# Hymba layer with attention, pooling, feed-forward block and gated per-layer embedding

A Trainium2 kernel in Tile, and a series of changes to it. Each change is traced through the code, then its result is given.

The kernel normalises 1024 tokens of width 1024, projects them, and runs eight sigmoid attention heads beside four windowed pooling groups. A projection, a squared-ReLU feed-forward block and a gated embedding follow, each closed by a layer norm. Most fp32 matmul operands are split into a high and a low part, and `mm3` adds three products in a PSUM bank; the feed-forward block pairs its slices into groups and forms seven block products per group, with a plain last group. Tiles of one tag share a fixed number of slots, data dependencies follow the written order, and `tc.manual_schedule` names the engines whose order is kept as written in some phases. The `Stream` object `fill` spreads projection steps between attention tiles.

## The inputs

The reference program's inputs, by name, type and shape:

~~~text
x: float32 [1, 1024, 1024]
p: float32 [1, 1, 1024, 256]
emb_ln_g: float32 [1024]
emb_ln_b: float32 [1024]
w_in: float32 [1, 1024, 2048]
attn_out_g: float32 [1, 512]
w_pool: float32 [1, 4, 128, 128]
pool_scale: float32 [1, 512]
w_out: float32 [1, 1024, 1024]
ln1_g: float32 [1, 1024]
ln1_b: float32 [1, 1024]
w_up: float32 [1, 1024, 4096]
w_down: float32 [1, 4096, 1024]
ln2_g: float32 [1, 1024]
ln2_b: float32 [1, 1024]
w_ple: float32 [1, 256, 1024]
w_ple_gate: float32 [1, 1024, 1024]
ln3_g: float32 [1, 1024]
ln3_b: float32 [1, 1024]
~~~

## The kernel

This version passes the check below.

~~~python
from contextlib import ExitStack
import concourse.bass as bass
import concourse.tile as tile
from concourse import mybir
from concourse.masks import make_identity
from concourse._compat import with_exitstack
F32 = mybir.dt.float32
F32R = mybir.dt.float32r
AF = mybir.ActivationFunctionType
ALU = mybir.AluOpType
AX = mybir.AxisListType
PSUM = bass.MemoryType.PSUM
DRAM = bass.MemoryType.DRAM
P = 128
S = 1024
D = 1024
NT = S // P
NK = D // P
CH = 512
NH = 8
HD = 64
FF = 4096
NF = FF // P
WINDOWS = (2, 4, 8, 16)
PAD = 16
ALPHA = float(2 ** 0.25)
LN_EPS = 1e-5
RMS_EPS = 1e-6
@with_exitstack
def hymba_layer(ctx: ExitStack, tc: tile.TileContext, x, p, emb_g, emb_b, w_in, attn_g, w_pool,
                pool_scale, w_out, ln1_g, ln1_b, w_up, w_down, ln2_g, ln2_b, w_ple, w_gate,
                ln3_g, ln3_b, out):
    nc = tc.nc
    V, A, G, T = nc.vector, nc.scalar, nc.gpsimd, nc.tensor
    x, out, p = x[0], out[0], p[0, 0]
    w_in, w_pool, w_out, w_up, w_down = w_in[0], w_pool[0], w_out[0], w_up[0], w_down[0]
    w_ple, w_gate = w_ple[0], w_gate[0]
    const = ctx.enter_context(tc.tile_pool(name="const", bufs=1))
    small = ctx.enter_context(tc.tile_pool(name="small", bufs=4))
    sb = ctx.enter_context(tc.tile_pool(name="sb", bufs=1))
    pspool = ctx.enter_context(tc.tile_pool(name="ps", bufs=1, space=PSUM))
    dram = ctx.enter_context(tc.tile_pool(name="dram", bufs=1, space=DRAM))
    BUFS = {"X": 16, "K": 13, "V": 4, "ra": 4, "at": 4, "VS": 2, "DG": 1, "wr": 2, "wt": 4}
    def slot(tag, name, dt=F32):
        return sb.tile([P, 1024], dt, name=name, tag=tag, bufs=BUFS[tag])
    def bank(tag, name="bk"):
        return pspool.tile([P, CH], F32, name=name, tag=tag, bufs=2)
    def split(src, h, l, eng=None):
        A.copy(out=h, in_=src)
        (eng or V).tensor_tensor(out=l, in0=src, in1=h.bitcast(F32), op=ALU.subtract)
    def mm3(ps, lh, ll, rh, rl, start, stop):
        T.matmul(ps, lhsT=lh, rhs=rh, start=start, stop=False)
        T.matmul(ps, lhsT=lh, rhs=rl, start=False, stop=False)
        T.matmul(ps, lhsT=ll, rhs=rh, start=False, stop=stop)
    def load(dst, src):
        nc.sync.dma_start(out=dst, in_=src)
    def load_split(src, h, l, shape=None, eng=None):
        raw = slot("wr", "wraw")
        load(raw.rearrange(*shape[:1], **shape[1]) if shape else raw, src)
        split(raw, h, l, eng)
    def load_rows(tag, vec, name):
        t = slot(tag, name)
        load(t, vec.unsqueeze(0).broadcast_to([P, D]))
        return t
    def col_block(w, c0):
        h, l = slot("wt", "wh", F32R), slot("wt", "wl", F32R)
        sh = ("p (k c) -> p k c", dict(c=P))
        load_split(w[:, c0:c0 + P].rearrange("(k p) c -> p k c", p=P), h, l, sh)
        return h.rearrange(sh[0], **sh[1]), l.rearrange(sh[0], **sh[1])
    def layer_norm(src, dst, g, b, tag="", st=None, done=None):
        if st is None:
            st = small.tile([P, 2, 6], F32, name="st", tag="st" + tag)
            for n in range(2):
                V.bn_stats(out=st[:, n, :], in_=src[:, n * CH:(n + 1) * CH])
        mv = small.tile([P, 2], F32, name="mv", tag="mv" + tag)
        V.bn_aggr(out=mv, in_=st)
        var = small.tile([P, 1], F32, name="var", tag="var" + tag)
        V.tensor_scalar_add(out=var, in0=mv[:, 1:2], scalar1=LN_EPS)
        rs = small.tile([P, 1], F32, name="rs", tag="rs" + tag)
        G.tensor_tensor(out=rs, in0=var, in1=mhalf[:, 0:1], op=ALU.pow)
        parts = [slice(0, CH), slice(CH, D)] if done else [slice(0, D)]
        for cs in parts:
            V.scalar_tensor_tensor(out=dst[:, cs], in0=src[:, cs], scalar=mv[:, 0:1],
                                   in1=g[:, cs], op0=ALU.subtract, op1=ALU.mult)
        for cs in parts:
            V.scalar_tensor_tensor(out=dst[:, cs], in0=dst[:, cs], scalar=rs, in1=b[:, cs],
                                   op0=ALU.mult, op1=ALU.add)
            if done:
                done(cs)
    def transposed(src, tags, k0, n):
        tp = bank(tags, "tp")
        for j in range(n):
            T.transpose(tp[:, j * P:(j + 1) * P], src[:, (k0 + j) * P:(k0 + j + 1) * P], ident)
        return tp[:, 0:n * P].rearrange("p (k t) -> p k t", t=P)
    ident = const.tile([P, P], F32, name="ident")
    make_identity(nc, ident)
    mhalf = const.tile([P, 16], F32, name="mhalf")
    V.memset(mhalf, -0.5)
    rc = const.tile([P, 16], F32, name="rc")
    for i in range(16):
        V.memset(rc[:, i:i + 1], 1.0 / (i + 1))
    hm = const.tile([P, 2], F32, name="hm")
    V.memset(hm, 0.0)
    V.memset(hm[0:HD, 0:1], 1.0 / HD)
    V.memset(hm[HD:P, 1:2], 1.0 / HD)
    eps = const.tile([P, 1], F32, name="eps")
    V.memset(eps, RMS_EPS)
    osc = const.tile([P, NK], F32, name="osc")
    xspill = dram.tile([NT, P, D], F32, name="xspill")
    xh = [[slot("X", "xh", F32R).rearrange("p (k t) -> p k t", t=CH) for _ in range(4)]
          for _ in range(2)]
    xl = [[slot("X", "xl", F32R).rearrange("p (k t) -> p k t", t=CH) for _ in range(4)]
          for _ in range(2)]
    def x_ap(parts, k, c):
        return parts[c][k // 2][:, k % 2, :]
    wv, xt, xn = [], {}, {}
    for kk in range(4):
        wv.append((slot("at" if kk < 2 else "ra", "wvh", F32R),
                   slot("at" if kk < 2 else "ra", "wvl", F32R)))
    vraw = [slot("V", f"vraw{j}") for j in range(4)]
    def fetch0(i):
        xt[i] = slot("K", "xt")
        load(xt[i], x[i * P:(i + 1) * P, :])
    def fetch_wv(kk):
        load_split(w_in[kk * 256:(kk + 1) * 256, 1024:1536]
                   .rearrange("(k p) c -> p k c", p=P), *wv[kk],
                   ("p (k c) -> p k c", dict(c=CH)), G if kk else V)
    def norm0(i):
        xn[i] = slot("K", "xn")
        layer_norm(xt[i], xn[i], g0, b0)
        ts = slice(i % 4 * P, (i % 4 + 1) * P)
        for q in range(2):
            tp = transposed(xn[i], "b4", 4 * q, 4)
            for m in range(2):
                split(tp[:, 2 * m:2 * m + 2, :], xh[i // 4][2 * q + m][:, :, ts],
                      xl[i // 4][2 * q + m][:, :, ts])
    def values(i):
        ts = slice(i % 4 * P, (i % 4 + 1) * P)
        pv = bank("b0", "pv")
        for k in range(NK):
            wh, wl = wv[k // 2]
            cs = slice(k % 2 * CH, (k % 2 + 1) * CH)
            mm3(pv, x_ap(xh, k, i // 4)[:, ts], x_ap(xl, k, i // 4)[:, ts], wh[:, cs], wl[:, cs],
                k == 0, k == NK - 1)
        for j in range(4):
            A.copy(out=vraw[j][:, i * P:(i + 1) * P], in_=pv[:, j * P:(j + 1) * P])
    class Stream:
        def __init__(self):
            self.parts, self.names, self.due, self.rate = [], [], 0.0, 0.0
        def add(self, steps, name=None):
            self.parts.append(steps)
            self.names.append(name)
        def run(self, n):
            while n > 0 and self.parts:
                if next(self.parts[0], None) is None:
                    self.parts.pop(0)
                    self.names.pop(0)
                else:
                    n -= 1
        def share(self, amount):
            self.due += amount * self.rate
            self.run(int(self.due))
            self.due -= int(self.due)
        def until(self, name):
            while name in self.names:
                self.run(1)
        def finish(self):
            self.run(1 << 30)
    fill = Stream()
    rows = [slice(0, HD), slice(HD, P)]
    blocks = []
    for pr in range(4):
        blocks += [pr * P, 512 + pr * P]
    blocks += [1536 + g * P for g in (3, 2, 1, 0)]
    loaded = {}
    def fetch(c0):
        if c0 not in loaded:
            loaded[c0] = col_block(w_in, c0)
    def proj_chunk(c0, c, evacuate):
        fetch(c0)
        wh, wl = loaded[c0]
        pq = bank("b0", "pq")
        for k in range(NK):
            mm3(pq, wh[:, k, :], wl[:, k, :], x_ap(xh, k, c), x_ap(xl, k, c),
                k == 0, k == NK - 1)
            if k == 1 and blocks.index(c0) + 1 < len(blocks):
                fetch(blocks[blocks.index(c0) + 1])
            if k == NK - 1:
                evacuate(slice(c * CH, (c + 1) * CH), pq)
            yield True
    def queries_keys(pr):
        t = {}
        def q_out(cs, pq):
            if "qs" not in t:
                t["qs"] = [slot("K", "qs", F32R) for _ in range(2)]
            for j in range(2):
                r, r2, qs = rows[j], rows[1 - j], t["qs"][j]
                A.copy(out=qs[r, cs], in_=pq[r])
                V.tensor_tensor(out=qs[r2, cs], in0=pq[r], in1=qs.bitcast(F32)[r, cs],
                                op=ALU.subtract)
        def k_out(cs, pq):
            if "kl" not in t:
                t["kl"] = slot("K", "kl", F32R)
                t["kh"] = [slot("K", "kh", F32R) for _ in range(2)]
            for j in range(2):
                r, kh = rows[j], t["kh"][j]
                hf = kh.bitcast(F32)
                A.copy(out=kh[r, cs], in_=pq[r])
                V.tensor_tensor(out=t["kl"][r, cs], in0=pq[r], in1=hf[r, cs], op=ALU.subtract)
                nc.sync.dma_start(out=hf[rows[1 - j], cs], in_=hf[r, cs])
        for c in range(2):
            fill.add(proj_chunk(pr * P, c, q_out))
            fill.add(proj_chunk(512 + pr * P, c, k_out), (pr, c))
        return t
    def head_parts(t, j):
        return t["qs"][j], t["qs"][j][rows[j]], t["kh"][j], t["kl"][rows[j]]
    pspill = dram.tile([NT, P, D], F32, name="pspill")
    def embed_start(half):
        praw = slot("VS", "praw").rearrange("p (i e) -> p i e", e=256)
        load(praw, p[half * CH:(half + 1) * CH, :].rearrange("(i q) e -> q i e", q=P))
        if half == 0:
            for k in range(2):
                pw.append((slot("K", "pwh", F32R), slot("K", "pwl", F32R)))
                load_split(w_ple[k * P:(k + 1) * P, :], *pw[k])
        ph, pl = [slot("K", nm, F32R).rearrange("p (k t) -> p k t", t=CH) for nm in ("ph", "pl")]
        for i in range(4):
            ts = slice(i * P, (i + 1) * P)
            split(transposed(praw[:, i, :], "b6", 0, 2), ph[:, :, ts], pl[:, :, ts])
        pt.append((ph, pl))
    def embed(i):
        ts = slice(i % 4 * P, (i % 4 + 1) * P)
        ph, pl = pt[i // 4]
        pe = slot("wt" if i < 4 else "VS", "pe")
        for c in range(2):
            cs = slice(c * CH, (c + 1) * CH)
            ps = bank("b2", "pe")
            for k in range(2):
                mm3(ps, ph[:, k, ts], pl[:, k, ts], pw[k][0][:, cs], pw[k][1][:, cs],
                    k == 0, k == 1)
            A.copy(out=pe[:, cs], in_=ps)
        embedded[i] = pe
    def leave_embed(i):
        load(pspill[i], embedded[i])
    embedded = {}
    pw, pt = [], []
    heads = {pr: queries_keys(pr) for pr in range(4)}
    def leave0(i):
        load(xspill[i], xn[i])
    with tc.manual_schedule(engines={mybir.EngineType.SP}):
        embed_start(0)
        fetch0(0)
        g0 = load_rows("K", emb_g, "g0")
        b0 = load_rows("K", emb_b, "b0")
        fetch_wv(0)
        fetch_wv(1)
        fetch0(1)
    norm0(0)
    embed(0)
    fetch0(2)
    fetch_wv(2)
    fetch_wv(3)
    embed(1)
    load(osc[:, 0:4], attn_g[0].rearrange("(k p) -> p k", p=P))
    load(osc[:, 4:8], pool_scale[0].rearrange("(k p) -> p k", p=P))
    for i in range(NT):
        if i and i + 2 < NT:
            fetch0(i + 2)
        if i + 1 < NT:
            norm0(i + 1)
        if i == 2:
            embed_start(1)
        if i + 2 < NT:
            embed(i + 2)
        values(i)
        if i == 1:
            leave_embed(0)
            leave_embed(1)
            leave0(0)
        if i:
            leave0(i)
            if i + 1 < NT:
                leave_embed(i + 1)
        if i in (4, 6):
            fill.run(8)
    fill.until((0, 0))
    diag = slot("DG", "diag")
    V.memset(diag, 0.0)
    V.tensor_copy(out=diag[:, S - P:S], in_=ident)
    oraw = {}
    RATES = (0.37, 0.6)
    def head_values(pr, j):
        vs = slot("VS", "vs", F32R).rearrange("p (t d) -> p t d", d=P)
        vv = vraw[pr].rearrange("p (t d) -> p t d", d=P)[:, :, j * HD:(j + 1) * HD]
        split(vv, vs[:, :, 0:HD], vs[:, :, HD:P], G)
        return vs
    class Tile:
        def __init__(self, pr, j, t):
            self.pr, self.j, self.t, self.n = pr, j, t, (t + 1) * P
    def weigh(k):
        if k.t == 0:
            k.vs = head_values(k.pr, k.j)
        else:
            k.vs = tiles[tiles.index(k) - 1].vs
        t, n = k.t, k.n
        qs, qh, kh, kl = head_parts(heads[k.pr], k.j)
        if n <= CH:
            ra = slot("ra", "ra")
            rr, aa = ra[:, 0:CH], ra[:, CH:S]
        else:
            rr, aa = slot("ra", "rr"), slot("ra", "aa")
        for c in range(0, n, CH):
            e = min(n, c + CH)
            z = bank("b2", "z")[:, 0:e - c]
            T.matmul(z, lhsT=qs[:, t * P:(t + 1) * P], rhs=kh[:, c:e], start=True, stop=False)
            T.matmul(z, lhsT=qh[:, t * P:(t + 1) * P], rhs=kl[:, c:e], start=False, stop=True)
            A.activation(out=rr[:, c:e], in_=z, func=AF.Sigmoid, scale=-0.125)
            A.activation(out=aa[:, c:e], in_=z, func=AF.Sigmoid, scale=0.125)
        V.tensor_tensor_scan(out=rr[:, 0:n][:, ::-1], data0=rr[:, 0:n][:, ::-1],
                             data1=diag[:, S - n:S][:, ::-1], initial=0.0,
                             op0=ALU.mult, op1=ALU.add)
        V.tensor_tensor(out=aa[:, 0:n - 1], in0=aa[:, 0:n - 1], in1=rr[:, 1:n], op=ALU.mult)
        G.memset(aa[:, n - 1:n], 0.0)
        k.aa = aa
    def turn(k):
        if k.t % 2 == 0:
            k.parts = []
            for c in range(0, k.t + 2, 4):
                k.parts.append([slot("at", nm, F32R).rearrange("p (k t) -> p k t", t=2 * P)
                                for nm in ("ath", "atl")])
        else:
            k.parts = tiles[tiles.index(k) - 1].parts
        us = slice(k.t % 2 * P, (k.t % 2 + 1) * P)
        for c in range(0, k.t + 1, 4):
            m = min(4, k.t + 1 - c)
            tr = transposed(k.aa, "b4", c, m)
            h, l = k.parts[c // 4]
            split(tr, h[:, 0:m, us], l[:, 0:m, us])
    def gather(k):
        o, nb = bank("b6", "o"), k.t + 1
        todo = [(i, 0) for i in range(nb)] + [(i, 1) for i in range(nb)][::-1]
        for n, (i, w) in enumerate(todo):
            s0 = P if i == nb - 1 else 0
            T.matmul(o[:, s0:2 * P], lhsT=k.vs[:, i, :],
                     rhs=k.parts[i // 4][w][:, i % 4, s0:2 * P],
                     start=(n == 0), stop=(n == len(todo) - 1))
        ob = small.tile([HD, 2 * P], F32, name="ob", bufs=2)
        A.copy(out=ob, in_=o[HD:P, 0:2 * P])
        if k.pr not in oraw:
            oraw[k.pr] = slot("K", "oraw")
        V.tensor_tensor(out=oraw[k.pr][rows[k.j], (k.t - 1) * P:(k.t + 1) * P],
                        in0=o[0:HD, 0:2 * P], in1=ob, op=ALU.add)
    def rms_square(pr):
        sq[pr] = slot("ra", "sq")
        A.activation(out=sq[pr], in_=oraw[pr], func=AF.Square)
    def rms_stats(pr):
        pm = bank("b6", "pm")[:, 0:2 * NT]
        for i in range(NT):
            T.matmul(pm[:, 2 * i:2 * i + 2], lhsT=sq[pr][:, i * P:(i + 1) * P], rhs=hm,
                     start=True, stop=True)
        rs = small.tile([P, 2 * NT], F32, name="rms", bufs=2)
        A.activation(out=rs, in_=pm, func=AF.Identity, bias=eps)
        G.tensor_tensor(out=rs, in0=rs, in1=mhalf, op=ALU.pow)
        ms[pr] = slot("V", "ms")
        G.tensor_copy(out=ms[pr].rearrange("p (n d) -> p n d", d=HD),
                      in_=rs.unsqueeze(2).broadcast_to([P, 2 * NT, HD]))
    def rms_apply(pr, c):
        cs = slice(c * CH, (c + 1) * CH)
        pb = bank("b6", "pb")
        for i in range(4):
            T.transpose(pb[:, i * P:(i + 1) * P],
                        ms[pr][:, (4 * c + i) * P:(4 * c + i + 1) * P], ident)
        V.scalar_tensor_tensor(out=oraw[pr][:, cs], in0=oraw[pr][:, cs],
                               scalar=osc[:, pr:pr + 1], in1=pb, op0=ALU.mult, op1=ALU.mult)
    pooled = {}
    def pool_steps(g):
        t = {}
        def u_out(cs, pq):
            if not t:
                t["h"], t["l"] = slot("K", "uh", F32R), slot("K", "ul", F32R)
            split(pq, t["h"][:, cs], t["l"][:, cs])
        return [proj_chunk(1536 + g * P, c, u_out) for c in range(2)] + [pool_group(g, t)]
    def pool_group(g, t):
        uh, ul = t["h"], t["l"]
        w = WINDOWS[g]
        wpr = small.tile([P, P], F32, name="wpr", bufs=1)
        load(wpr, w_pool[g])
        wph = small.tile([P, P], F32R, name="wph", bufs=1)
        wpl = small.tile([P, P], F32R, name="wpl", bufs=1)
        split(wpr, wph, wpl)
        y = slot("K", "y")
        for c in range(2):
            cs = slice(c * CH, (c + 1) * CH)
            pp = bank("b0", "pp")
            mm3(pp, wph, wpl, uh[:, cs], ul[:, cs], True, True)
            A.activation(out=y[:, cs], in_=pp, func=AF.Identity, scale=osc[:, 4 + g:5 + g])
            yield True
        s, n = y, 1
        while n < w:
            s2 = slot("K", "s2")
            G.tensor_tensor(out=s2[:, n:], in0=s[:, n:], in1=s[:, 0:S - n], op=ALU.add)
            A.copy(out=s2[:, 0:n], in_=s[:, 0:n])
            s, n = s2, 2 * n
        d = pooled[g] = slot("V", "pooled")
        V.scalar_tensor_tensor(out=d, in0=s, scalar=1.0 / w, in1=y, op0=ALU.mult,
                               op1=ALU.subtract)
        e = small.tile([P, 16], F32, name="e", bufs=2)
        V.tensor_tensor(out=e[:, 0:w - 1], in0=s[:, 0:w - 1], in1=rc[:, 0:w - 1], op=ALU.mult)
        V.tensor_tensor(out=d[:, 0:w - 1], in0=e[:, 0:w - 1], in1=y[:, 0:w - 1],
                        op=ALU.subtract)
    sq, ms = {}, {}
    tiles = [Tile(pr, j, t) for pr in range(4) for j in range(2) for t in range(NT)]
    groups = [pool_steps(g) for g in (3, 2, 1, 0)]
    for g in range(4):
        fill.add(groups[g][0])
        if g:
            fill.add(groups[g - 1][2])
        fill.add(groups[g][1])
    fill.add(groups[3][2])
    later = {}
    with tc.manual_schedule(engines={mybir.EngineType.PE}):
        for n in range(-2, len(tiles)):
            if n >= 0:
                k = tiles[n]
                turn(k)
            if n + 2 < len(tiles):
                ahead = tiles[min(n + 3, len(tiles) - 1)]
                if ahead.j == 0 and ahead.t % 4 == 0:
                    fill.until((ahead.pr, ahead.t // 4))
                weigh(tiles[n + 2])
            fill.rate = RATES[0] if n < 48 else RATES[1]
            if n < 0:
                fill.run(3)
            else:
                fill.share(k.n / P + 1.5)
                if k.t % 2:
                    gather(k)
                for f, *args in later.pop(n, ()):
                    f(*args)
                if k.j == 1 and k.t == NT - 1:
                    rms_square(k.pr)
                    later.setdefault(n + 2, []).append((rms_stats, k.pr))
                    later.setdefault(n + 8, []).append((rms_apply, k.pr, 0))
                    later.setdefault(n + 10, []).append((rms_apply, k.pr, 1))
        fill.run(4)
        rms_stats(3)
        fill.finish()
        rms_apply(3, 0)
        rms_apply(3, 1)
    def up_weights(f):
        h, l = slot("wt", "wh", F32R), slot("wt", "wl", F32R)
        sh = ("p (k c) -> p k c", dict(c=P))
        load_split(w_up[:, f * P:(f + 1) * P].rearrange("(k p) c -> p k c", p=P), h, l, sh, G)
        return h.rearrange(sh[0], **sh[1]), l.rearrange(sh[0], **sh[1])
    mixh, mixl = {}, {}
    NG = NF // 2
    korder = (7, 6, 5, 4, 0, 1, 2, 3)
    def mix(k):
        mixh[k], mixl[k] = slot("X", "mixh", F32R), slot("X", "mixl", F32R)
        split(pooled[k - 4] if k >= 4 else oraw[k], mixh[k], mixl[k])
    g1 = load_rows("VS", ln1_g[0], "g1")
    b1 = load_rows("VS", ln1_b[0], "b1")
    xres = [slot("ra" if i < 4 else "at", f"xres{i}") for i in range(NT)]
    for i in range(NT):
        load(xres[i], xspill[i])
    x1h, x1l = [], []
    tags = iter(["K"] * 13 + ["V"] * 3)
    for c in range(2):
        x1h.append([])
        x1l.append([])
        for q in range(4):
            x1h[c].append(slot(next(tags), "x1h", F32R).rearrange("p (k t) -> p k t", t=CH))
            x1l[c].append(slot(next(tags), "x1l", F32R).rearrange("p (k t) -> p k t", t=CH))
    accs = ("b0", "b2", "b4")
    engines = {"V": V, "G": G}
    takes = ("VVVVVVVV", "GVGVGVGV", "GGGGGGVG")
    for r0 in range(0, NT, 3):
        tiles = range(r0, min(NT, r0 + 3))
        acc = {(i, c): bank(accs[i - r0], "acc") for i in tiles for c in range(2)}
        for n, k in enumerate(korder):
            wh, wl = slot("wt", "wh", F32R), slot("wt", "wl", F32R)
            load_split(w_out[k * P:(k + 1) * P, :], wh, wl, eng=engines[takes[r0 // 3][n]])
            if r0 == 0:
                mix(k)
            for i in tiles:
                ts = slice(i * P, (i + 1) * P)
                for c in range(2):
                    cs = slice(c * CH, (c + 1) * CH)
                    mm3(acc[i, c], mixh[k][:, ts], mixl[k][:, ts], wh[:, cs], wl[:, cs],
                        n == 0, n == NK - 1)
        if r0 + 3 >= NT:
            upw = {(0, f): up_weights(f) for f in range(2)}
        for i in tiles:
            for c in range(2):
                cs = slice(c * CH, (c + 1) * CH)
                V.scalar_tensor_tensor(out=xres[i][:, cs], in0=xres[i][:, cs], scalar=ALPHA,
                                       in1=acc[i, c], op0=ALU.mult, op1=ALU.add)
            layer_norm(xres[i], xres[i], g1, b1)
            ts = slice((i % 4) * P, (i % 4 + 1) * P)
            for q in range(2):
                tp = transposed(xres[i], "b6", 4 * q, 4)
                for m in range(2):
                    split(tp[:, 2 * m:2 * m + 2, :], x1h[i // 4][2 * q + m][:, :, ts],
                          x1l[i // 4][2 * q + m][:, :, ts])
    parts = {}
    for name in ("a11", "a12", "a22", "s1", "s2", "s3", "s4",
                 "b11", "b21", "b22", "t1", "t2", "t3", "t4"):
        t = slot("X", name, F32R)
        parts[name] = t[:, 0:CH], t[:, CH:S]
    value = {}
    for name, tag in (("a1", "X"), ("a2", "X"), ("b1", "V"), ("b2", "DG")):
        t = slot(tag, name)
        value[name] = t
        value[name + "1"], value[name + "2"] = t[:, 0:CH], t[:, CH:S]
    PLAIN = {"a11": "a11", "a12": "s2", "a21": "s1", "a22": "a22",
             "b11": "b11", "b12": "t1", "b22": "t2", "b21": "t4"}
    def part(name, of=None, eng=None):
        split(value[of or name], *parts[name], eng or (V if name[0] in "as" else G))
    def sub(dst, a, b, op=ALU.subtract):
        (V if dst[0] == "a" else G).tensor_tensor(out=value[dst], in0=value[a], in1=value[b],
                                                  op=op)
    def up(g, name):
        c, f = int(name[1]) - 1, int(name[2]) - 1
        if (g, f) not in upw:
            upw[g, f] = up_weights(2 * g + f)
        wh, wl = upw[g, f]
        pu = bank("b0", "pu")
        for k in range(NK):
            mm3(pu, wh[:, k, :], wl[:, k, :], x1h[c][k // 2][:, k % 2, :],
                x1l[c][k // 2][:, k % 2, :], k == 0, k == NK - 1)
        rl = value[name]
        A.activation(out=rl, in_=pu, func=AF.Relu)
        V.tensor_tensor(out=rl, in0=rl, in1=rl, op=ALU.mult)
    def down_weights(g):
        for r in range(2):
            load(value["b%d" % (r + 1)], w_down[(2 * g + r) * P:(2 * g + r + 1) * P, :])
    ORDER = ("a21", "a11", "a22", "a12")
    FIRST = ("a11", "a12", "a21", "a22")
    def operands(n):
        if n == 0:
            part("b11")
            sub("b11", "b12", "b11")
            sub("b12", "b22", "b12")
        if n == 1:
            part("a11")
            sub("a11", "a11", "a21")
            part("t1", "b11")
            sub("b11", "b22", "b11")
            part("t2", "b11")
            sub("b11", "b21", "b11")
        if n == 2:
            part("a22")
            sub("a21", "a21", "a22", ALU.add)
            sub("a22", "a22", "a11")
            part("s2", "a22")
            part("s1", "a21")
            part("s3", "a11")
            part("t4", "b11")
            part("t3", "b12")
        if n == 3:
            part("a12")
            sub("a12", "a12", "a22")
            part("s4", "a12")
            part("b22")
            part("b21")
    def plain_operands(n):
        for name in (("a11", "b11"), ("a12", "b12", "b22"), ("a21", "b21"), ("a22",))[n]:
            part(PLAIN[name], name)
    started = set()
    u2 = [slot("VS", "u2") for _ in range(2)]
    def into(r, t, c, src, eng=None):
        i, cs = 4 * r + t, slice(c * CH, (c + 1) * CH)
        if (i, c) in started:
            (eng or V).tensor_tensor(out=xres[i][:, cs], in0=xres[i][:, cs], in1=src, op=ALU.add)
        else:
            started.add((i, c))
            V.scalar_tensor_tensor(out=xres[i][:, cs], in0=xres[i][:, cs], scalar=ALPHA,
                                   in1=src, op0=ALU.mult, op1=ALU.add)
    def shared(t):
        return u2[t // 2][:, t % 2 * CH:(t % 2 + 1) * CH]
    products = (("a11", "b11", ("u", (0, 0))), ("s2", "t2", ("u",)),
                ("s1", "t1", ((0, 1), (1, 1))), ("a22", "t4", ((1, 0),)),
                ("s3", "t3", ((1, 0), (1, 1))), ("s4", "b22", ((0, 1),)),
                ("a12", "b21", ((0, 0),)))
    turns = [0]
    def down_bank():
        turns[0] += 1
        return bank(("b2", "b4", "b6")[turns[0] % 3], "pd")
    def down(n):
        (a, b, to), t = products[n // 4], n % 4
        (ah, al), (bh, bl), ts = parts[a], parts[b], slice(t * P, (t + 1) * P)
        ps = down_bank()
        mm3(ps, ah[:, ts], al[:, ts], bh, bl, True, True)
        for d in to:
            if d != "u":
                into(d[0], t, d[1], ps)
            elif "u%d" % t not in started:
                started.add("u%d" % t)
                A.copy(out=shared(t), in_=ps)
            else:
                V.tensor_tensor(out=shared(t), in0=shared(t), in1=ps, op=ALU.add)
    def plain(i):
        r, t = i // 4, i % 4
        ts = slice(t * P, (t + 1) * P)
        for c in range(2):
            ps = down_bank()
            for f in range(2):
                (ah, al), (bh, bl) = [parts[PLAIN[name]] for name in
                                      ("a%d%d" % (r + 1, f + 1), "b%d%d" % (f + 1, c + 1))]
                mm3(ps, ah[:, ts], al[:, ts], bh, bl, f == 0, f == 1)
            into(r, t, c, ps)
    down_weights(0)
    for name in FIRST:
        up(0, name)
    for n in range(4):
        operands(n)
    for g in range(NG - 1):
        last = g + 1 == NG - 1
        for n, name in enumerate(FIRST if last else ORDER):
            if n == 0:
                down_weights(g + 1)
            up(g + 1, name)
            for m in range(7 * n, 7 * n + 7):
                down(m)
            if last and n >= 1:
                r, c = ((0, 1), (1, 0), (1, 1))[n - 1]
                for t in range(4):
                    into(r, t, c, shared(t), G)
            (plain_operands if last else operands)(n)
    gw, graw = [], []
    tags = iter(["K"] * 13 + ["V"] * 3)
    raws = iter(["wr"] * 2 + ["wt"] * 4 + ["wr"] * 2)
    g2 = load_rows("VS", ln2_g[0], "g2")
    b2 = load_rows("VS", ln2_b[0], "b2")
    def gate_rest(k):
        h, l = gw[k]
        G.tensor_tensor(out=l, in0=graw[k], in1=h.bitcast(F32), op=ALU.subtract)
    for k in range(NK):
        gw.append((slot(next(tags), "gwh", F32R), slot(next(tags), "gwl", F32R)))
        graw.append(slot(next(raws), "graw"))
        load(graw[k], w_gate[k * P:(k + 1) * P, :])
        A.copy(out=gw[k][0], in_=graw[k])
        if k < 6:
            gate_rest(k)
    g3 = load_rows("DG", ln3_g[0], "g3")
    b3 = load_rows("V", ln3_b[0], "b3")
    x2 = {}
    def norm2(i):
        layer_norm(xres[i], xres[i], g2, b2, "2")
    def turn2(i):
        x2[i] = [slot("X", nm, F32R).rearrange("p (k t) -> p k t", t=P) for nm in ("x2h", "x2l")]
        tps = [transposed(xres[i], "b0", 4 * q, 4) for q in range(2)]
        for q, tp in enumerate(tps):
            A.copy(out=x2[i][0][:, 4 * q:4 * q + 4, :], in_=tp)
        return tps
    def rest2(i, tps):
        for q, tp in enumerate(tps):
            ks = slice(4 * q, 4 * q + 4)
            V.tensor_tensor(out=x2[i][1][:, ks, :], in0=tp, in1=x2[i][0].bitcast(F32)[:, ks, :],
                            op=ALU.subtract)
    def gate(i, sg, pe, cs, c, eng):
        (xh2, xl2) = x2[i]
        pg = bank("b6" if c % 2 else "b4", "pg")[:, 0:cs.stop - cs.start]
        for k in range(NK):
            mm3(pg, xh2[:, k, :], xl2[:, k, :], gw[k][0][:, cs], gw[k][1][:, cs],
                k == 0, k == NK - 1)
        A.activation(out=sg[:, cs], in_=pg, func=AF.Sigmoid)
        eng.tensor_tensor(out=sg[:, cs], in0=sg[:, cs], in1=pe[:, cs], op=ALU.mult)
    def merge(i, sg, cs):
        V.scalar_tensor_tensor(out=xres[i][:, cs], in0=xres[i][:, cs], scalar=ALPHA,
                               in1=sg[:, cs], op0=ALU.mult, op1=ALU.add)
    def store(i, cs):
        load(out[i * P:(i + 1) * P, cs], xres[i][:, cs])
    halves = (slice(0, CH), slice(CH, D))
    quarters = [slice(c, c + 256) for c in range(0, D, 256)]
    with tc.manual_schedule(engines={mybir.EngineType.PE, mybir.EngineType.DVE}):
        with tc.manual_schedule(engines={mybir.EngineType.Pool}):
            plain(0)
            plain(1)
            norm2(0)
            for k in (6, 7):
                gate_rest(k)
            for i in range(2, 5):
                plain(i)
            norm2(1)
        tps = turn2(0)
        rest2(0, tps)
        for i in range(5, NT):
            plain(i)
        for i in range(NT):
            last = i == NT - 1
            sg, pe = slot("X", "sg"), slot("X", "pe")
            load(pe, pspill[i])
            if not last:
                gate(i, sg, pe, halves[0], 0, G)
                tps = turn2(i + 1)
                gate(i, sg, pe, halves[1], 1, G)
            if i:
                layer_norm(xres[i - 1], xres[i - 1], g3, b3)
                store(i - 1, slice(0, D))
            if not last:
                rest2(i + 1, tps)
                if i + 2 < NT:
                    norm2(i + 2)
                for cs in halves:
                    merge(i, sg, cs)
        st = small.tile([P, 4, 6], F32, name="st", tag="st4")
        for c, cs in enumerate(quarters):
            gate(i, sg, pe, cs, c, V)
            merge(i, sg, cs)
            V.bn_stats(out=st[:, c, :], in_=xres[i][:, cs])
        layer_norm(xres[i], xres[i], g3, b3, st=st, done=lambda cs: store(i, cs))
_INS = ['x', 'p', 'emb_ln_g', 'emb_ln_b', 'w_in', 'attn_out_g', 'w_pool', 'pool_scale', 'w_out',
        'ln1_g', 'ln1_b', 'w_up', 'w_down', 'ln2_g', 'ln2_b', 'w_ple', 'w_ple_gate',
        'ln3_g', 'ln3_b']
_OUTS = [((1, 1024, 1024), 'float32')]
def kernel(**inputs):
    import numpy as _np
    import concourse.bacc as _bacc
    import concourse.tile as _tile
    from concourse import mybir as _mybir
    from concourse.bass_utils import run_bass_kernel_spmd as _run
    nc = _bacc.Bacc("TRN2", target_bir_lowering=False, num_devices=1)
    arrays, args = {}, []
    for name in _INS:
        a = _np.ascontiguousarray(inputs[name])
        arrays[f"in_{name}_dram"] = a
        args.append(nc.dram_tensor(f"in_{name}_dram", a.shape, _mybir.dt.from_np(a.dtype), kind="ExternalInput").ap())
    for i, (shape, dtype) in enumerate(_OUTS):
        dt = _mybir.dt.from_np(_np.dtype(dtype))
        args.append(nc.dram_tensor(f"out_{i}_dram", shape, dt, kind="ExternalOutput").ap())
    with _tile.TileContext(nc, schedule_with_timeline_sim=True) as tc:
        hymba_layer(tc, *args)
    r = _run(nc, [arrays], core_ids=[0])
    got = tuple(r.results[0][f"out_{i}_dram"] for i in range(len(_OUTS)))
    return got[0]
~~~

## The check

Each version is built for the chip and then run in the instruction-level simulator with its race detector on. The run must end, and the outputs must be finite and agree with the reference within bounds. A version can fail by a data race (a PSUM bank conflict among them), a semaphore race, a deadlock, NaN or inf, wrong values, a read of memory that it has not written, or a refusal by the build. The simulator fills memory that was never written with NaN and refuses most reads of bytes that still belong to an earlier tile. Tile gives a tile its slot at its first write; tiles of one tag take their slots in the order in which the code first writes them, while other ready work may be reordered; a deadlock over slots is found when the kernel is built.

## Change 1, to the kernel above

~~~diff
--- before.py
+++ after.py
@@ -48,10 +48,10 @@
     def split(src, h, l, eng=None):
         A.copy(out=h, in_=src)
         (eng or V).tensor_tensor(out=l, in0=src, in1=h.bitcast(F32), op=ALU.subtract)
-    def mm3(ps, lh, ll, rh, rl, start, stop):
-        T.matmul(ps, lhsT=lh, rhs=rh, start=start, stop=False)
-        T.matmul(ps, lhsT=lh, rhs=rl, start=False, stop=False)
-        T.matmul(ps, lhsT=ll, rhs=rh, start=False, stop=stop)
+    def mm3(ps, lh, ll, rh, rl, start, stop, **kw):
+        T.matmul(ps, lhsT=lh, rhs=rh, start=start, stop=False, **kw)
+        T.matmul(ps, lhsT=lh, rhs=rl, start=False, stop=False, **kw)
+        T.matmul(ps, lhsT=ll, rhs=rh, start=False, stop=stop, **kw)
     def load(dst, src):
         nc.sync.dma_start(out=dst, in_=src)
     def load_split(src, h, l, shape=None, eng=None):
@@ -543,6 +543,12 @@
         if n == 1:
             part("a11")
             sub("a11", "a11", "a21")
+        if n == 2:
+            sub("a21", "a21", "a22", ALU.add)
+            part("s1", "a21")
+            part("s3", "a11")
+            sub("a11", "a22", "a11")
+            part("s2", "a11")
             part("t1", "b11")
             sub("b11", "b22", "b11")
             part("t2", "b11")
@@ -558,46 +564,44 @@
             part("t3", "b12")
         if n == 3:
             part("a12")
-            sub("a12", "a12", "a22")
+            sub("a12", "a12", "a11")
             part("s4", "a12")
+            part("b21")
             part("b22")
-            part("b21")
+            part("a22")
+            part("t4", "b11")
     def plain_operands(n):
-        for name in (("a11", "b11"), ("a12", "b12", "b22"), ("a21", "b21"), ("a22",))[n]:
+        for name in (("a11", "b11"), ("a12", "b22"), ("a21", "b12"), ("a22", "b21"))[n]:
             part(PLAIN[name], name)
     started = set()
-    u2 = [slot("VS", "u2") for _ in range(2)]
-    def into(r, t, c, src, eng=None):
+    def into(r, t, c, src):
         i, cs = 4 * r + t, slice(c * CH, (c + 1) * CH)
         if (i, c) in started:
-            (eng or V).tensor_tensor(out=xres[i][:, cs], in0=xres[i][:, cs], in1=src, op=ALU.add)
+            V.tensor_tensor(out=xres[i][:, cs], in0=xres[i][:, cs], in1=src, op=ALU.add)
         else:
             started.add((i, c))
             V.scalar_tensor_tensor(out=xres[i][:, cs], in0=xres[i][:, cs], scalar=ALPHA,
                                    in1=src, op0=ALU.mult, op1=ALU.add)
-    def shared(t):
-        return u2[t // 2][:, t % 2 * CH:(t % 2 + 1) * CH]
-    products = (("a11", "b11", ("u", (0, 0))), ("s2", "t2", ("u",)),
-                ("s1", "t1", ((0, 1), (1, 1))), ("a22", "t4", ((1, 0),)),
-                ("s3", "t3", ((1, 0), (1, 1))), ("s4", "b22", ((0, 1),)),
-                ("a12", "b21", ((0, 0),)))
+    products = {"p1": ("a11", "b11", 0, 0), "p6": ("s2", "t2", 0, 1), "p7": ("s3", "t3", 1, 1),
+                "p4": ("a22", "t4", 1, 0), "p5": ("s1", "t1", 1, 1), "p3": ("s4", "b22", 0, 1),
+                "p2": ("a12", "b21", 0, 0)}
+    sums = {}
+    def down(name, t):
+        a, b, r, c = products[name]
+        (ah, al), (bh, bl), ts = parts[a], parts[b], slice(t * P, (t + 1) * P)
+        first = name in ("p1", "p5", "p2")
+        if first:
+            sums[t] = sums.get(t, {})
+        key = {"p5": "b6", "p3": "b6", "p2": "b0"}.get(name, "b2" if t < 2 else "b4")
+        if first:
+            sums[t][key] = bank(key, "pd")
+        ps = sums[t][key]
+        mm3(ps, ah[:, ts], al[:, ts], bh, bl, first, True, skip_group_check=not first)
+        into(r, t, c, ps)
     turns = [0]
     def down_bank():
         turns[0] += 1
         return bank(("b2", "b4", "b6")[turns[0] % 3], "pd")
-    def down(n):
-        (a, b, to), t = products[n // 4], n % 4
-        (ah, al), (bh, bl), ts = parts[a], parts[b], slice(t * P, (t + 1) * P)
-        ps = down_bank()
-        mm3(ps, ah[:, ts], al[:, ts], bh, bl, True, True)
-        for d in to:
-            if d != "u":
-                into(d[0], t, d[1], ps)
-            elif "u%d" % t not in started:
-                started.add("u%d" % t)
-                A.copy(out=shared(t), in_=ps)
-            else:
-                V.tensor_tensor(out=shared(t), in0=shared(t), in1=ps, op=ALU.add)
     def plain(i):
         r, t = i // 4, i % 4
         ts = slice(t * P, (t + 1) * P)
@@ -619,12 +623,11 @@
             if n == 0:
                 down_weights(g + 1)
             up(g + 1, name)
-            for m in range(7 * n, 7 * n + 7):
-                down(m)
-            if last and n >= 1:
-                r, c = ((0, 1), (1, 0), (1, 1))[n - 1]
-                for t in range(4):
-                    into(r, t, c, shared(t), G)
+            for t in range(4):
+                down(("p1", "p6", "p7", "p4")[n], t)
+            for t in range(n // 2 * 2, n // 2 * 2 + 2):
+                down(("p5", "p3")[n % 2], t)
+            down("p2", n)
             (plain_operands if last else operands)(n)
     gw, graw = [], []
     tags = iter(["K"] * 13 + ["V"] * 3)
~~~

The change replaces the `u2` scheme with named products that accumulate in held PSUM banks through `sums`, and reorders `operands` and `plain_operands` to match. Two things are to be checked: whether the banks in `sums` keep each partial sum until the next product adds to it, and whether `operands` applies each sum and difference to `value` exactly once per group.

`bank(key, "pd")` is called only for `p1`, `p5` and `p2`. At n = 0 `p1` takes both `b2` and both `b4` banks for t = 0 to 3; `p6`, `p7` and `p4` look the same tiles up at n = 1, 2, 3, and nothing else in the loop asks for those tags. `p5` and `p3` share the two `b6` banks, first for t = 0, 1, then for t = 2, 3. The Trainium skill's PSUM page says only TensorE changes the written bits, so the reads in `into` leave them set and later matmuls add. The banks hold.

`operands` now has two `if n == 2:` blocks. Write A for what `up` stored. The first block sets `a21` = A21 + A22 and `a11` = A21 + A22 − A11, and fills `s1`, `s3` and `s2` correctly.

The second block adds again: `a21` = A21 + 2·A22, and `a22` becomes A11 − A21. It then overwrites `s1` and `s2` from these values and `s3` from `a11`, which is now A21 + A22 − A11, and `part("a22")` at n = 3 stores A11 − A21. So `p5`, `p6` and `p7` multiply wrong operands in each of the 15 groups. `p4` does too: up to g = 13 it reads the next group's `a22` and `t4`, which the second block writes at n = 2 before `p4` runs at n = 3, and at g = 14 it reads A11 − A21.

Verdict: it gives wrong values.

Result: the version gave wrong values.

~~~text
output 0 (1, 1024, 1024): relative error 1.145e+00 (under 2e-2 is asked for); farthest at (0, 130, 1003): 53.90571975708008 for -12.421425819396973
~~~

## Change 2, to the kernel above

~~~diff
--- before.py
+++ after.py
@@ -48,10 +48,10 @@
     def split(src, h, l, eng=None):
         A.copy(out=h, in_=src)
         (eng or V).tensor_tensor(out=l, in0=src, in1=h.bitcast(F32), op=ALU.subtract)
-    def mm3(ps, lh, ll, rh, rl, start, stop):
-        T.matmul(ps, lhsT=lh, rhs=rh, start=start, stop=False)
-        T.matmul(ps, lhsT=lh, rhs=rl, start=False, stop=False)
-        T.matmul(ps, lhsT=ll, rhs=rh, start=False, stop=stop)
+    def mm3(ps, lh, ll, rh, rl, start, stop, **kw):
+        T.matmul(ps, lhsT=lh, rhs=rh, start=start, stop=False, **kw)
+        T.matmul(ps, lhsT=lh, rhs=rl, start=False, stop=False, **kw)
+        T.matmul(ps, lhsT=ll, rhs=rh, start=False, stop=stop, **kw)
     def load(dst, src):
         nc.sync.dma_start(out=dst, in_=src)
     def load_split(src, h, l, shape=None, eng=None):
@@ -543,61 +543,57 @@
         if n == 1:
             part("a11")
             sub("a11", "a11", "a21")
+        if n == 2:
+            sub("a21", "a21", "a22", ALU.add)
+            part("s1", "a21")
+            part("s3", "a11")
+            sub("a11", "a22", "a11")
+            part("s2", "a11")
             part("t1", "b11")
             sub("b11", "b22", "b11")
             part("t2", "b11")
             sub("b11", "b21", "b11")
-        if n == 2:
-            part("a22")
-            sub("a21", "a21", "a22", ALU.add)
-            sub("a22", "a22", "a11")
-            part("s2", "a22")
-            part("s1", "a21")
-            part("s3", "a11")
-            part("t4", "b11")
             part("t3", "b12")
         if n == 3:
             part("a12")
-            sub("a12", "a12", "a22")
+            sub("a12", "a12", "a11")
             part("s4", "a12")
+            part("b21")
             part("b22")
-            part("b21")
+            part("a22")
+            part("t4", "b11")
     def plain_operands(n):
-        for name in (("a11", "b11"), ("a12", "b12", "b22"), ("a21", "b21"), ("a22",))[n]:
+        for name in (("a11", "b11"), ("a12", "b22"), ("a21", "b12"), ("a22", "b21"))[n]:
             part(PLAIN[name], name)
     started = set()
-    u2 = [slot("VS", "u2") for _ in range(2)]
-    def into(r, t, c, src, eng=None):
+    def into(r, t, c, src):
         i, cs = 4 * r + t, slice(c * CH, (c + 1) * CH)
         if (i, c) in started:
-            (eng or V).tensor_tensor(out=xres[i][:, cs], in0=xres[i][:, cs], in1=src, op=ALU.add)
+            V.tensor_tensor(out=xres[i][:, cs], in0=xres[i][:, cs], in1=src, op=ALU.add)
         else:
             started.add((i, c))
             V.scalar_tensor_tensor(out=xres[i][:, cs], in0=xres[i][:, cs], scalar=ALPHA,
                                    in1=src, op0=ALU.mult, op1=ALU.add)
-    def shared(t):
-        return u2[t // 2][:, t % 2 * CH:(t % 2 + 1) * CH]
-    products = (("a11", "b11", ("u", (0, 0))), ("s2", "t2", ("u",)),
-                ("s1", "t1", ((0, 1), (1, 1))), ("a22", "t4", ((1, 0),)),
-                ("s3", "t3", ((1, 0), (1, 1))), ("s4", "b22", ((0, 1),)),
-                ("a12", "b21", ((0, 0),)))
+    products = {"p1": ("a11", "b11", 0, 0), "p6": ("s2", "t2", 0, 1), "p7": ("s3", "t3", 1, 1),
+                "p4": ("a22", "t4", 1, 0), "p5": ("s1", "t1", 1, 1), "p3": ("s4", "b22", 0, 1),
+                "p2": ("a12", "b21", 0, 0)}
+    sums = {}
+    def down(name, t):
+        a, b, r, c = products[name]
+        (ah, al), (bh, bl), ts = parts[a], parts[b], slice(t * P, (t + 1) * P)
+        first = name in ("p1", "p5", "p2")
+        if first:
+            sums[t] = sums.get(t, {})
+        key = {"p5": "b6", "p3": "b6", "p2": "b0"}.get(name, "b2" if t < 2 else "b4")
+        if first:
+            sums[t][key] = bank(key, "pd")
+        ps = sums[t][key]
+        mm3(ps, ah[:, ts], al[:, ts], bh, bl, first, True, skip_group_check=not first)
+        into(r, t, c, ps)
     turns = [0]
     def down_bank():
         turns[0] += 1
         return bank(("b2", "b4", "b6")[turns[0] % 3], "pd")
-    def down(n):
-        (a, b, to), t = products[n // 4], n % 4
-        (ah, al), (bh, bl), ts = parts[a], parts[b], slice(t * P, (t + 1) * P)
-        ps = down_bank()
-        mm3(ps, ah[:, ts], al[:, ts], bh, bl, True, True)
-        for d in to:
-            if d != "u":
-                into(d[0], t, d[1], ps)
-            elif "u%d" % t not in started:
-                started.add("u%d" % t)
-                A.copy(out=shared(t), in_=ps)
-            else:
-                V.tensor_tensor(out=shared(t), in0=shared(t), in1=ps, op=ALU.add)
     def plain(i):
         r, t = i // 4, i % 4
         ts = slice(t * P, (t + 1) * P)
@@ -619,12 +615,11 @@
             if n == 0:
                 down_weights(g + 1)
             up(g + 1, name)
-            for m in range(7 * n, 7 * n + 7):
-                down(m)
-            if last and n >= 1:
-                r, c = ((0, 1), (1, 0), (1, 1))[n - 1]
-                for t in range(4):
-                    into(r, t, c, shared(t), G)
+            for t in range(4):
+                down(("p1", "p6", "p7", "p4")[n], t)
+            for t in range(n // 2 * 2, n // 2 * 2 + 2):
+                down(("p5", "p3")[n % 2], t)
+            down("p2", n)
             (plain_operands if last else operands)(n)
     gw, graw = [], []
     tags = iter(["K"] * 13 + ["V"] * 3)
~~~

The change keeps the running sums of the down products in PSUM banks held in `sums`, drops `u2`, and moves operand preparation to later steps. Two things are to be checked: whether each `parts` entry is rewritten only after the last `down` of the earlier group reads it, and whether every matmul without `first` finds its intended partial sum in the bank.

`down` reads `a11`, `b11` for `p1` at n = 0; `s2`, `t2` at n = 1; `s3`, `t3` at n = 2; `a22`, `t4` at n = 3. `p5` reads `s1`, `t1` at n = 0 and 2, `p3` reads `s4`, `b22` at n = 1 and 3, and `p2` reads `a12`, `b21` at every n. After those calls `operands(0)` rewrites `b11`, `operands(1)` `a11`, `operands(2)` the entries `s1` to `s3` and `t1` to `t3`, and `operands(3)` the other six. `plain_operands` rewrites `a11`, `b11`, then `s2`, `t2`, then `s1`, `t1`, then `a22`, `t4`. Each entry is rewritten after its last read. The sources hold too: from n = 2 `a11` is A21 + A22 − A11, which `s2` and the new `s4` lines take, and `b11` keeps the value of `t4` from n = 2 to n = 3.

`p1` starts four banks, two of `b2` and two of `b4`; `p6`, `p7` and `p4` add into them through `sums[t][key]`. `p5` starts two `b6` banks for t = 0, 1, `p3` finishes them at n = 1, and the pair serves t = 2, 3 at n = 2, 3. Each start covers all 512 columns. By the Trainium skill's PSUM page only TensorE changes the written bits, so the reads in `into` leave them set and each later matmul adds to its intended sum.

Verdict: it passes the check.

Result: the version passed the check.

## Change 3, to the kernel above

~~~diff
--- before.py
+++ after.py
@@ -230,7 +230,7 @@
     def embed(i):
         ts = slice(i % 4 * P, (i % 4 + 1) * P)
         ph, pl = pt[i // 4]
-        pe = slot("wt" if i < 4 else "VS", "pe")
+        pe = slot("VS", "pe")
         for c in range(2):
             cs = slice(c * CH, (c + 1) * CH)
             ps = bank("b2", "pe")
@@ -291,7 +291,7 @@
     def head_values(pr, j):
         vs = slot("VS", "vs", F32R).rearrange("p (t d) -> p t d", d=P)
         vv = vraw[pr].rearrange("p (t d) -> p t d", d=P)[:, :, j * HD:(j + 1) * HD]
-        split(vv, vs[:, :, 0:HD], vs[:, :, HD:P], G)
+        split(vv, vs[:, :, 0:HD], vs[:, :, HD:P])
         return vs
     class Tile:
         def __init__(self, pr, j, t):
@@ -363,14 +363,15 @@
         ms[pr] = slot("V", "ms")
         G.tensor_copy(out=ms[pr].rearrange("p (n d) -> p n d", d=HD),
                       in_=rs.unsqueeze(2).broadcast_to([P, 2 * NT, HD]))
-    def rms_apply(pr, c):
-        cs = slice(c * CH, (c + 1) * CH)
-        pb = bank("b6", "pb")
-        for i in range(4):
-            T.transpose(pb[:, i * P:(i + 1) * P],
-                        ms[pr][:, (4 * c + i) * P:(4 * c + i + 1) * P], ident)
-        V.scalar_tensor_tensor(out=oraw[pr][:, cs], in0=oraw[pr][:, cs],
-                               scalar=osc[:, pr:pr + 1], in1=pb, op0=ALU.mult, op1=ALU.mult)
+    def rms_apply(pr):
+        for c in range(2):
+            cs = slice(c * CH, (c + 1) * CH)
+            pb = bank("b6", "pb")
+            for i in range(4):
+                T.transpose(pb[:, i * P:(i + 1) * P],
+                            ms[pr][:, (4 * c + i) * P:(4 * c + i + 1) * P], ident)
+            V.scalar_tensor_tensor(out=oraw[pr][:, cs], in0=oraw[pr][:, cs],
+                                   scalar=osc[:, pr:pr + 1], in1=pb, op0=ALU.mult, op1=ALU.mult)
     pooled = {}
     def pool_steps(g):
         t = {}
@@ -423,13 +424,13 @@
                 k = tiles[n]
                 turn(k)
             if n + 2 < len(tiles):
-                ahead = tiles[min(n + 3, len(tiles) - 1)]
+                ahead = tiles[min(n + 4, len(tiles) - 1)]
                 if ahead.j == 0 and ahead.t % 4 == 0:
                     fill.until((ahead.pr, ahead.t // 4))
                 weigh(tiles[n + 2])
             fill.rate = RATES[0] if n < 48 else RATES[1]
             if n < 0:
-                fill.run(3)
+                fill.run(2)
             else:
                 fill.share(k.n / P + 1.5)
                 if k.t % 2:
@@ -439,13 +440,11 @@
                 if k.j == 1 and k.t == NT - 1:
                     rms_square(k.pr)
                     later.setdefault(n + 2, []).append((rms_stats, k.pr))
-                    later.setdefault(n + 8, []).append((rms_apply, k.pr, 0))
-                    later.setdefault(n + 10, []).append((rms_apply, k.pr, 1))
+                    later.setdefault(n + 8, []).append((rms_apply, k.pr))
         fill.run(4)
         rms_stats(3)
         fill.finish()
-        rms_apply(3, 0)
-        rms_apply(3, 1)
+        rms_apply(3)
     def up_weights(f):
         h, l = slot("wt", "wh", F32R), slot("wt", "wl", F32R)
         sh = ("p (k c) -> p k c", dict(c=P))
@@ -472,7 +471,7 @@
             x1l[c].append(slot(next(tags), "x1l", F32R).rearrange("p (k t) -> p k t", t=CH))
     accs = ("b0", "b2", "b4")
     engines = {"V": V, "G": G}
-    takes = ("VVVVVVVV", "GVGVGVGV", "GGGGGGVG")
+    takes = ("VVVVVVVV", "VGVGVGVG", "GGGGGGGG")
     for r0 in range(0, NT, 3):
         tiles = range(r0, min(NT, r0 + 3))
         acc = {(i, c): bank(accs[i - r0], "acc") for i in tiles for c in range(2)}
~~~

The change puts every `pe` of `embed` in tag `VS`, moves the `head_values` subtraction to the vector engine, merges the `rms_apply` halves, shifts the `fill` look-ahead and alters `takes`. Two things are to be checked: whether each `VS` slot can be freed by `leave_embed` before a later `pe` or `praw` needs it, and whether `fill` projects queries and keys before `weigh` reads them within the `K` slots.

Tag `VS` has two slots, first written in the order `praw`, `pe` 0 to 3, the second `praw`, `pe` 4 to 7. The transposes in `embed_start(0)` free the first `praw` for `pe` 1. `pe` 2 needs `leave_embed(0)`, `pe` 3 needs `leave_embed(1)`, and the second `praw` needs `leave_embed(2)`. `embed(2)` is written at i = 0 and `leave_embed(0)` only at i = 1. But a store reads only its own `pe`, and the SP manual block closes after `fetch0(1)`, so a ready store passes waiting work. Every slot is freed.

`fill.until((0, 0))` serves tiles 0 to 3. Tile 4 is `ahead` at n = 0 and `weigh` reads it at n = 2; tiles 16, 20 and the later boundaries are also met two steps early.

A head pair takes five `K` tiles. The fill stands at step 33 after `until((0, 1))`; at rate 0.37 it reaches step 104, pair 3's `qs`, at n = 31, after pair 1's last `weigh` at n = 29. Pairs 2 and 3 with three `oraw` make 13, the `K` count. `uh` follows at n = 46, after pair 2's last `weigh` at n = 45.

Verdict: it passes the check.

Result: the version passed the check.

## Change 4, on top of change 3

~~~diff
--- before.py
+++ after.py
@@ -230,7 +230,7 @@
     def embed(i):
         ts = slice(i % 4 * P, (i % 4 + 1) * P)
         ph, pl = pt[i // 4]
-        pe = slot("VS", "pe")
+        pe = slot("wt" if i < 4 else "VS", "pe")
         for c in range(2):
             cs = slice(c * CH, (c + 1) * CH)
             ps = bank("b2", "pe")
@@ -291,7 +291,7 @@
     def head_values(pr, j):
         vs = slot("VS", "vs", F32R).rearrange("p (t d) -> p t d", d=P)
         vv = vraw[pr].rearrange("p (t d) -> p t d", d=P)[:, :, j * HD:(j + 1) * HD]
-        split(vv, vs[:, :, 0:HD], vs[:, :, HD:P])
+        split(vv, vs[:, :, 0:HD], vs[:, :, HD:P], G)
         return vs
     class Tile:
         def __init__(self, pr, j, t):
@@ -424,13 +424,13 @@
                 k = tiles[n]
                 turn(k)
             if n + 2 < len(tiles):
-                ahead = tiles[min(n + 4, len(tiles) - 1)]
+                ahead = tiles[min(n + 3, len(tiles) - 1)]
                 if ahead.j == 0 and ahead.t % 4 == 0:
                     fill.until((ahead.pr, ahead.t // 4))
                 weigh(tiles[n + 2])
             fill.rate = RATES[0] if n < 48 else RATES[1]
             if n < 0:
-                fill.run(2)
+                fill.run(3)
             else:
                 fill.share(k.n / P + 1.5)
                 if k.t % 2:
~~~

The change returns the first four `pe` tiles to tag `wt`, the `head_values` subtraction to `G`, and the `fill` look-ahead and opening run to `n + 3` and 3. Two things are to be checked: whether `leave_embed` frees the `wt` slots before `col_block` needs them, and whether `fill.until` completes each query and key block before `weigh` reads it.

`pe` 0 to 3 take the four `wt` slots, and the next tiles of that tag are the `wh` and `wl` of `col_block`. `leave_embed(0)`, `leave_embed(1)` and `leave_embed(2)` are written at i = 1 and `leave_embed(3)` at i = 2; each reads only its own `pe`. The first `col_block` comes from `fill.run(8)` at i = 4, so all four stores precede it and none waits on a projection. In `VS`, `pe` 4 and 5 follow the transposes of the two `praw`, and `pe` 6 and 7 follow `leave_embed(4)` and `leave_embed(5)`.

A name `(pr, c)` is attached to the key chunk, which is added after the query chunk of the same c. `until` returns only when that generator is exhausted, so `q_out` and `k_out` have both been written. `fill.until((0, 0))` before the loop serves tiles 0 to 3, whose keys lie in the first 512 columns. Tile 4 is `ahead` at n = 1 and `weigh` reads it at n = 2. Tiles 16, 20, 32, 36, 48 and 52 are also met one step before their `weigh`. The `G` subtraction touches only `vraw` and `vs`, both in SBUF.

Verdict: it passes the check.

Result: the version passed the check.

## Change 5, on top of change 3

~~~diff
--- before.py
+++ after.py
@@ -105,6 +105,10 @@
     V.memset(hm[HD:P, 1:2], 1.0 / HD)
     eps = const.tile([P, 1], F32, name="eps")
     V.memset(eps, RMS_EPS)
+    hb = const.tile([2, P], F32, name="hb")
+    hp = bank("b6", "hp")
+    T.transpose(hp[0:2, 0:P], hm, ident)
+    A.activation(out=hb, in_=hp[0:2, 0:P], func=AF.Copy, scale=float(HD))
     osc = const.tile([P, NK], F32, name="osc")
     xspill = dram.tile([NT, P, D], F32, name="xspill")
     xh = [[slot("X", "xh", F32R).rearrange("p (k t) -> p k t", t=CH) for _ in range(4)]
@@ -124,7 +128,7 @@
     def fetch_wv(kk):
         load_split(w_in[kk * 256:(kk + 1) * 256, 1024:1536]
                    .rearrange("(k p) c -> p k c", p=P), *wv[kk],
-                   ("p (k c) -> p k c", dict(c=CH)), G if kk else V)
+                   ("p (k c) -> p k c", dict(c=CH)), G if kk % 2 else V)
     def norm0(i):
         xn[i] = slot("K", "xn")
         layer_norm(xt[i], xn[i], g0, b0)
@@ -252,36 +256,30 @@
         g0 = load_rows("K", emb_g, "g0")
         b0 = load_rows("K", emb_b, "b0")
         fetch_wv(0)
+        fetch0(1)
         fetch_wv(1)
-        fetch0(1)
-    norm0(0)
-    embed(0)
-    fetch0(2)
-    fetch_wv(2)
-    fetch_wv(3)
-    embed(1)
-    load(osc[:, 0:4], attn_g[0].rearrange("(k p) -> p k", p=P))
-    load(osc[:, 4:8], pool_scale[0].rearrange("(k p) -> p k", p=P))
-    for i in range(NT):
-        if i and i + 2 < NT:
-            fetch0(i + 2)
-        if i + 1 < NT:
-            norm0(i + 1)
-        if i == 2:
-            embed_start(1)
-        if i + 2 < NT:
-            embed(i + 2)
-        values(i)
-        if i == 1:
-            leave_embed(0)
-            leave_embed(1)
-            leave0(0)
-        if i:
-            leave0(i)
+        norm0(0)
+        embed(0)
+        fetch0(2)
+        fetch_wv(2)
+        fetch_wv(3)
+        load(osc[:, 0:4], attn_g[0].rearrange("(k p) -> p k", p=P))
+        load(osc[:, 4:8], pool_scale[0].rearrange("(k p) -> p k", p=P))
+        for i in range(NT):
+            if i + 3 < NT:
+                fetch0(i + 3)
             if i + 1 < NT:
-                leave_embed(i + 1)
-        if i in (4, 6):
-            fill.run(8)
+                norm0(i + 1)
+            if i == 3:
+                embed_start(1)
+            if i + 1 < NT:
+                embed(i + 1)
+            values(i)
+            if i:
+                leave_embed(i - 1)
+                leave0(i - 1)
+    leave_embed(NT - 1)
+    leave0(NT - 1)
     fill.until((0, 0))
     diag = slot("DG", "diag")
     V.memset(diag, 0.0)
@@ -353,23 +351,23 @@
         sq[pr] = slot("ra", "sq")
         A.activation(out=sq[pr], in_=oraw[pr], func=AF.Square)
     def rms_stats(pr):
-        pm = bank("b6", "pm")[:, 0:2 * NT]
-        for i in range(NT):
-            T.matmul(pm[:, 2 * i:2 * i + 2], lhsT=sq[pr][:, i * P:(i + 1) * P], rhs=hm,
-                     start=True, stop=True)
-        rs = small.tile([P, 2 * NT], F32, name="rms", bufs=2)
-        A.activation(out=rs, in_=pm, func=AF.Identity, bias=eps)
-        G.tensor_tensor(out=rs, in0=rs, in1=mhalf, op=ALU.pow)
-        ms[pr] = slot("V", "ms")
-        G.tensor_copy(out=ms[pr].rearrange("p (n d) -> p n d", d=HD),
-                      in_=rs.unsqueeze(2).broadcast_to([P, 2 * NT, HD]))
+        ms[pr] = slot("V", "ms")[0:2, :]
+        for c in range(2):
+            cs = slice(c * CH, (c + 1) * CH)
+            pm = bank("b6", "pm")
+            T.matmul(pm[0:2, :], lhsT=hm, rhs=sq[pr][:, cs], start=True, stop=True)
+            A.activation(out=ms[pr][:, cs], in_=pm[0:2, :], func=AF.Identity, bias=eps[0:2])
+        wide = small.tile([P, 16], F32, name="wide", bufs=2)
+        for j in range(2):
+            nc.sync.dma_start(out=wide[j * HD:(j + 1) * HD], in_=ms[pr][j:j + 1, :])
+        G.tensor_tensor(out=wide, in0=wide, in1=mhalf, op=ALU.pow)
+        for j in range(2):
+            nc.sync.dma_start(out=ms[pr][j:j + 1, :], in_=wide[j * HD:(j + 1) * HD])
     def rms_apply(pr):
         for c in range(2):
             cs = slice(c * CH, (c + 1) * CH)
             pb = bank("b6", "pb")
-            for i in range(4):
-                T.transpose(pb[:, i * P:(i + 1) * P],
-                            ms[pr][:, (4 * c + i) * P:(4 * c + i + 1) * P], ident)
+            T.matmul(pb, lhsT=hb, rhs=ms[pr][:, cs], start=True, stop=True)
             V.scalar_tensor_tensor(out=oraw[pr][:, cs], in0=oraw[pr][:, cs],
                                    scalar=osc[:, pr:pr + 1], in1=pb, op0=ALU.mult, op1=ALU.mult)
     pooled = {}
~~~

The change extends the manual SP schedule over the whole first phase, reorders its loads and spills, and computes the RMS factors in two rows broadcast through `hb`. Two things are to be checked: whether the DMAs through `wide` return every factor to its own place in `ms[pr]`, and whether each SP load, including `praw`, gets its slot from work not queued behind it.

`ms[pr]` is two rows of 1024, and row j goes to `wide[j * HD:(j + 1) * HD]`, 64 partitions of 16. Element e lands at partition 64j + e // 16, column e % 16, and the second pair of DMAs reads it back in the same order. `mhalf` is also 128 by 16, and `hb` holds 1/64 × 64 = 1 on each row's own half. Every factor returns to its place.

`VS` has two slots, first written in the order `praw`, `pe` 0 to 3, the second `praw`. `pe` 1 takes the first `praw`'s slot, `pe` 2 follows `leave_embed(0)` at i = 1, and `pe` 3 follows `leave_embed(1)` at i = 2. At i = 3 `embed_start(1)` loads `praw` while `pe` 2 and `pe` 3 hold both slots.

`pe` 2 is freed by `leave_embed(i - 1)` at the end of i = 3, and `pe` 3 by the one at i = 4. Both are SP DMAs in the same manual block, behind the `praw` load. The load waits for a slot, the slot for a store, and the store for the load ahead of it. The block's SP order stops there, `fetch0(7)` is never issued, and everything that needs the last token tile waits.

Verdict: it deadlocks.

Result: the version deadlocked.

~~~text
DeadlockException: Deadlock detected!
Tile b2_4668 (needed by I-4672, InstDMACopy from kernel.py::56) is waiting for a slot of tag 'DG' of pool 'sb' (bufs=1); all of that tag's slots are held by diag_946.
Tile wpr_3643 (needed by I-3644, InstDMACopy from kernel.py::56) is waiting for a slot of tag 'wpr' (without tag= or offset=, a tile's tag is its name) of pool 'small' (bufs=1); all of that tag's slots are held by wpr_3401.
Tile wph_3403 (needed by I-3405, InstTensorCopy from kernel.py::49) is waiting for a slot of tag 'wph' (without tag= or offset=, a tile's tag is its name) of pool 'small' (bufs=1); all of that tag's slots are held by wph_3157.
Tile wh_909 (needed by I-913, InstTensorCopy from kernel.py::49) is waiting for a slot of tag 'wt' of pool 'sb' (bufs=4); all of that tag's slots are held by wh_859, wh_872, wl_860, wl_873.
[cut]
~~~
